# A change to a kernel

A Trainium2 kernel in raw Bass. Each change is traced through the code before it is run; then its result is given, and at the end why.

## The inputs

From the reference program:

~~~python
D_MODEL = 1024
BATCH = 1
SEQ = 512
DEPTH = 2
GRID_W = 64
CTX_LEN = 256
HEAD_DIM = 64
NA_HEADS = 4
NA_ROWS = 8
NA_COLS = 16
MLA_HEADS = 4
MLA_Q_LORA = 256
MLA_KV_LORA = 192
MLA_NOPE = 64
MLA_ROPE = 32
MLA_V = 64
SG_GROUPS = 4
SG_CHUNK = 128
SG_WIDTH = 256
GQA_HEADS = 4
GQA_KV_HEADS = 2
N_BRANCH = 4
BRANCH_WIDTH = 256
FFN_DIM = 2816
CONV_WIDTH = 3
Q_BLOCK = 128
ROPE_THETA = 10000.0
EPS = 1e-6
NEG_INF = -1e30
NA_IN = 3 * NA_HEADS * HEAD_DIM
MLA_IN = MLA_Q_LORA + MLA_KV_LORA + MLA_ROPE
SG_IN = 2 * SG_WIDTH
GQA_IN = (GQA_HEADS + 2 * GQA_KV_HEADS) * HEAD_DIM
IN_WIDTH = NA_IN + MLA_IN + SG_IN + GQA_IN
kernel_name = "hybrid_natten_mla_gmlp_gqa_diffusion_block"
~~~

The reference program's inputs, by name, type and shape:

~~~text
x: float32 [1, 512, 1024]
c: float32 [1, 1024]
ctx: float32 [1, 256, 1024]
c_ctx: float32 [1024]
w_ada: float32 [2, 1024, 6144]
b_ada: float32 [2, 6144]
w_in: float32 [2, 1024, 2272]
na_q_norm: float32 [2, 64]
na_k_norm: float32 [2, 64]
na_rpb: float32 [2, 4, 15, 31]
mla_cq_norm: float32 [2, 256]
mla_ckv_norm: float32 [2, 192]
mla_w_uq: float32 [2, 256, 384]
mla_w_ukv: float32 [2, 192, 512]
mla_q_norm: float32 [2, 96]
mla_k_norm: float32 [2, 96]
sg_v_norm: float32 [2, 256]
sg_w_s: float32 [2, 4, 128, 128]
sg_b_s: float32 [2, 4, 128]
gqa_q_norm: float32 [2, 64]
gqa_k_norm: float32 [2, 64]
w_branch: float32 [2, 4, 256, 1024]
w_gate: float32 [2, 4, 1024, 1024]
b_gate: float32 [2, 4, 1024]
w_out: float32 [2, 1024, 1024]
w_up: float32 [2, 1024, 5632]
conv_w: float32 [2, 3, 5632]
conv_b: float32 [2, 5632]
w_down: float32 [2, 2816, 1024]
~~~

## The kernel

This version passes the check below. Parts that the changes do not touch are left out, as marked.

~~~python
from contextlib import ExitStack
import concourse.bass as bass
from concourse import mybir
F32 = mybir.dt.float32
F32R = mybir.dt.float32r
ALU = mybir.AluOpType
ACT = mybir.ActivationFunctionType
AX = mybir.AxisListType
P = 128
D = 1024
KT = D // P
SEQ, CTX = 512, 256
T = SEQ + CTX
DEPTH = 2
# ... lines 15 to 18 left out
GROUPS = (8, 8, 6)
# ... lines 20 to 32 left out
N_BLOCKS = DEPTH * B_LAYER
ADA_T = 6 * KT
ADA_1 = 2 * KT
C_NAQ, C_NAK, C_GQ, C_GK, C_MQ, C_MK, C_CQ, C_CKV, C_MK2, C_BG = 0, 1, 2, 3, 4, 5, 6, 8, 10, 11
# ... lines 37 to 42 stand in the diff
ROT_MLA = [(i // 16) * 16 + (i + 8) % 16 for i in range(32)]
ROT_GQA = [(i + 16) % 32 for i in range(32)]
SIGNALS = """
# ... lines 46 to 52 stand in the diff
br_copy gate_sig gate_mul gate_add y_hi y_lo out_add
up_lin up_tap up_conv up_act up_mul up_hi up_lo down_add""".split()
class Base:
    def __init__(self):
# ... lines 57 to 74 left out
        self.kind, self.pair, self.heads, self.q0, self.keys, self.table = kind, pair, heads, q0, keys, table
# ... lines 76 to 100 left out
    return sum(x.stores for x in us[:u])
def groups_before(us, u):
    return sum(len(x.groups) for x in us[:u])
# ... lines 104 to 115 left out
    def __init__(self, name, visit, w, last=True, rows=P):
        self.name, self.visit, self.w, self.last, self.rows = name, visit, w, last, rows
def in_tiles(l):
    w = width(l)
    return [Tile("ckv0", 0, T), Tile("ckv1", 1, T, rows=96), Tile("gk", 2, T), Tile("cq0", 3, w), Tile("cq1", 4, w),
            Tile("gq0", 5, w), Tile("gq1", 6, w), Tile("uk0", 7, T, last=False), Tile("uk1", 7, T), Tile("nk0", 8, T),
            Tile("nk1", 9, T), Tile("uq0", 12, w, last=False), Tile("uq1", 12, w), Tile("nq0", 13, w),
            Tile("nq1", 14, w), Tile("uq2", 15, w, last=False), Tile("uq3", 15, w)]
# ... lines 124 to 127 left out
    def __init__(self, to, src, rows, w, gain, idx=0, rope=None, z=None):
        self.to, self.src, self.rows, self.w, self.gain, self.idx, self.rope = to, src, rows, w, gain, idx, rope
        self.z = len(src) if z is None else z
def items(l):
    w = width(l)
    at = {x.name: t for t, x in enumerate(in_tiles(l))}
    def mk(h):
        return Item("mk", [(at["uk%d" % h], 0, P, M_64)], (0, P), T, C_MK2, 2 * h, z=2)
    def mq(h):
        return Item("mq", [(at["uq%d" % h], 0, P, M_MLA)], (0, P), w, C_MQ, h, rope=2)
    def gq(t):
        return Item("gq", [(at["gq%d" % t], 0, P, M_64)], (0, P), w, C_GQ, t, rope=0)
    def nq(t):
        return Item("nq", [(at["nq%d" % t], 0, P, M_64)], (0, P), w, C_NAQ, t, z=len(segs(w)))
    def nk(t):
        return Item("nk", [(at["nk%d" % t], 0, P, M_64)], (0, P), T, C_NAK, t, z=2)
    return [Item("ckv", [(at["ckv0"], 0, P, M_192), (at["ckv1"], 0, HD, M_192)], (0, P), T, C_CKV),
            Item("kr", [(at["ckv1"], 64, 96, M_MLA)], (64, 96), T, C_MK, rope=2),
            Item("gk", [(at["gk"], 0, P, M_64)], (0, P), T, C_GK, 0, rope=0),
            Item("cq", [(at["cq0"], 0, P, M_256), (at["cq1"], 0, P, M_256)], (0, P), w, C_CQ),
            gq(0), gq(1), mk(0), mk(1), nk(0), nk(1), mq(0), mq(1), nq(0), nq(1), mq(2), mq(3)]
def events():
    g, s = (lambda t: ("gemm", t)), (lambda i: ("stat", i))
# ... lines 151 to 156 stand in the diff
    return max(i for i, x in enumerate(its) if any(src[0] == t for src in x.src))
# ... lines 158 to 164 stand in the diff
                sg_lo=2)
def att_counts(l):
    us = units(l)
    n, g, tables = len(us), groups_before(us, len(us)), sum(x.table is not None for x in us)
    return dict(scores=n, s_max=n, s_exp=2 * n, s_rinv=n, s_tr=g, s_pt=copies_before(us, n, False),
                s_pu=copies_before(us, n, True), s_pv=n, s_out=n, s_mul=n, s_hi=stores_before(us, n),
                s_lo=stores_before(us, n), s_tab=2 * tables, s_top=tables)
def norm_counts():
    return dict(sq=KT + 2, sq_sum=KT - 1, out_half=2, ss=2, y0=2, y_sq=2, newton=4, norm_u=2 * KT, norm_hi=2 * KT,
                norm_lo=2 * KT)
def first_norm_counts():
    return dict(sq=KT, y0=1, y_sq=1, newton=2, norm_u=2 * KT, norm_hi=2 * KT, norm_lo=2 * KT)
# ... lines 177 to 181 left out
    return next(b for b, (j0, j1) in enumerate(SHIFT_BATCHES) if j < j1)
# ... lines 183 to 187 left out
    return dict(up_lin=2 * n, up_tap=(2 * len(segs(w)) - 1) * 2 * n, up_conv=2 * n, up_act=n, up_mul=n, up_hi=n,
                up_lo=n)
def hybrid_backbone_kernel(nc, x_in, cc_in, cb_in, w_ada, w_mod, w_all, par, sg_gain, sg_ws, sg_bs, bias_na, mask_na,
# ... lines 191 to 193 left out
    with es:
        def sb(name, shape, dt=F32):
            return es.enter_context(nc.sbuf_tensor(name, shape, dt))
        def sem(name):
            return es.enter_context(nc.semaphore(name))
        XY = sb("XY", [P, KT * T])
        H_hi, H_lo = sb("H_hi", [P, KT, T], F32R), sb("H_lo", [P, KT, T], F32R)
        f_at = -(-nc.sbuf_base // 32) * 32
        F_hi, F_lo = sb("F_hi", [P, KT, T], F32R), sb("F_lo", [P, KT, T], F32R)
        FA = nc.alloc_sbuf_tensor_at("FA", [P, 2 * KT, T], F32, offset=f_at)
# ... lines 204 to 214 stand in the diff
        X3 = XY[:, :].rearrange("p (k t) -> p k t", k=KT)
        TAB = XY[:, 0:NHEAD * NAW].rearrange("p (h n) -> p h n", h=NHEAD)
        SGG, MASK = SGX[:, 0:256], SGX[:, 0:NAW]
        SGW = SGX[:, 256:768].rearrange("p (h n) -> p h n", h=NHEAD)
        SGB = SGX[:, 768:1024].rearrange("p (h n) -> p h n", h=2)
        TMA = TM[:, :, :].rearrange("p a t -> p (a t)")
        PB = [[XY[:, 3840 + T * i:3840 + T * (i + 1)] for i in range(2)], [XY[:, 5376:5376 + T], TM[:, 4, :]]]
# ... lines 222 to 227 stand in the diff
        CCZ = TT[:, 2 * P:2 * P + 32 * KT].rearrange("p (k m) -> p k m", k=KT)
        SH_SUM = TT[:, 5 * P:5 * P + 2]
        Y0, RT = [XY[:, 3840:3840 + T], XY[:, 5376:5376 + T]], XY[:, 3840 + T:3840 + 2 * T]
        RAW = [TM[:, 2, :], TM[:, 3, :], XY[:, 2 * T:3 * T], XY[:, 3 * T:4 * T]]
# ... lines 232 to 252 left out
        def pair(i, w=T):
            return PS[:, 1024 * i:1024 * i + w]
# ... lines 255 to 303 left out
        S = {n: sem(n) for n in SIGNALS}
# ... lines 305 to 330 left out
        def _(sp):
# ... lines 332 to 362 left out
            last = KT * (DEPTH * len(GROUPS) - 1) + 2 * (DEPTH - 1)
            for m in range(KT):
                sp.wait_ge(S["down_add"], last + m + 1)
# ... lines 366 to 368 left out
        def _(pool):
# ... lines 370 to 396 left out
            pool.dma_start(MT[:, :, :], mats_in).then_inc(S["const_loaded"], 16)
# ... lines 398 to 401 left out
            for l in range(DEPTH):
# ... lines 403 to 415 left out
                for f in (F_hi, F_lo):
                    nc.gpsimd.memset(f[HD:P, 3, :].bitcast(F32), 0.0).then_inc(S["f_zero"], 1)
# ... lines 418 to 444 left out
        def _(pe):
# ... lines 446 to 448 left out
            def mm(o, lhsT, rhs, start, stop):
                return nc.tensor.matmul(o, lhsT, rhs, start=start, stop=stop)
# ... lines 451 to 453 left out
            def gemm(pi, w, slot, terms):
# ... lines 455 to 467 left out
            def two_early_tiles(w, b, p):
                n_hi, n_lo = base["norm_hi"] - 2 * KT, base["norm_lo"] - 2 * KT
                for h, (s0, sn) in enumerate(halves(w)):
                    lag = KT if h == 0 else 3
                    for step in range(KT + lag):
                        for t, k in ((0, step), (1, step - lag)):
# ... lines 474 to 477 left out
                            if t == 0:
                                pe.wait_ge(S["norm_hi"], n_hi + KT * h + k + 1)
                                pe.wait_ge(S["norm_lo"], n_lo + KT * h + k + 1)
# ... lines 481 to 500 left out
            def shift_columns(j):
                b = shift_batch(j)
                pe.wait_ge(S["sh_row"], j + 1)
                pe.wait_ge(S["newton"], 1)
                wait(pe, "sh_add", 2 * (b - 1))
                n = 2 * (j - SHIFT_BATCHES[b][0])
                mm(bank(6 + b % 2)[:, n:n + 2], SH_ROW[j % 2], SH_SUM, True, True).then_inc(S["sh_tr"], 1)
# ... lines 508 to 511 left out
            def eighth_square(w, h):
                (s0, sn), b = halves(w)[h], base["sq"] - norm_counts()["sq"]
                pe.wait_ge(S["sq"], b + KT + 2 * h)
                mm(stat_at(w, h), MT[:, M_ONE, :], SQ[1][:, s0:s0 + sn], False, True).then_inc(S["ss"], 1)
            def first_norm():
                pe.wait_ge(S["const_loaded"], 16)
                for k in range(KT):
                    pe.wait_ge(S["sq"], k + 1)
# ... lines 520 to 531 left out
                for step in range(KT + 2):
                    for t, k in ((1, step - 2), (0, step)):
# ... lines 534 to 537 left out
                        if t == 0:
                            pe.wait_ge(S["norm_hi"], 2 * k + 2)
                            pe.wait_ge(S["norm_lo"], 2 * k + 2)
                        ins = gemm_k(t, T, t, k, KT, H_hi, H_lo)
                        if k == KT - 1:
                            ins.then_inc(S["block_done"], 1)
                    if step < 2:
                        two_shifts(4 + 2 * step)
                    if step == 1:
# ... lines 547 to 563 stand in the diff
                def terms_of(x):
                    if x.name[:2] == "uk":
                        h = int(x.name[2])
                        return f_terms([P * h, 256 + P * h], 2)
# ... lines 568 to 571 left out
                def part(pi, w, slot, terms, k0, k1):
                    for k in range(k0, k1):
                        c, r, m, hi, lo = terms[k]
                        for s0, sn in segs(w):
                            for q, (x, y) in enumerate(((W_hi, hi), (W_hi, lo), (W_lo, hi))):
                                ins = mm(pair(pi)[0:m, s0:s0 + sn], x[0:r, slot, c:c + m], y[0:r, s0:s0 + sn],
# ... lines 578 to 582 left out
                def free_pair(p):
# ... lines 584 to 586 left out
                    t = next(t for t in range(len(tiles)) if turn(t) == p - 3)
                    pe.wait_ge(S["in_raw"], base["in_raw"] + t + 1)
                def value_tiles(due):
                    for p in NV_TURNS:
                        free_pair(p)
                    for g in range(2):
                        b = b0 + V_NV + g
                        have_block(b)
                        for m in range(2):
                            for kk in range(4):
                                k = 4 * g + kk
                                c = 256 * kk + P * m
                                for s0, sn in segs(T):
                                    for q, (x, y) in enumerate(((W_hi, H_hi), (W_hi, H_lo), (W_lo, H_hi))):
# ... lines 601 to 615 stand in the diff
                for what, t in events()[2:]:
                    if what == "stat":
                        due.append(t)
                        continue
                    if what == "values":
                        value_tiles(due)
                    elif what == "gates":
                        have_block(b0 + V_SU0)
                        free_pair(19)
                        with_statistics(19, Tile("su0", V_SU0, width(l)), H_TERMS, due)
                    else:
                        x = tiles[t]
                        have_block(b0 + x.visit)
                        if t >= 3:
                            free_pair(turn(t))
                        if x.name[0] == "u":
                            pe.wait_ge(S["in_lo"], base["in_lo"] + (2 if x.name[1] == "k" else 4))
                            pe.wait_ge(S["f_zero"], 2 * (l + 1))
                        with_statistics(turn(t), x, terms_of(x), due)
                    due = []
                def su_tile(pi, visit):
                    have_block(b0 + visit)
                    gemm(pi, width(l), (b0 + visit) % 2, H_TERMS).then_inc(S["block_done"], 1)
                def nv_transposes(at, tbs):
                    for n, (tb, m) in enumerate((tb, m) for tb in tbs for m in range(2)):
                        ins = nc.tensor.transpose(PS[:, at + P * n:at + P * n + P], NVF[m][:, P * tb:P * tb + P],
                                                  MT[:, M_ID, :])
                    ins.then_inc(S["nv_tr"], 1)
                pe.wait_ge(S["in_raw"], base["in_raw"] + 17)
                for g in range(4):
                    b = b0 + V_TOK + g
# ... lines 647 to 653 stand in the diff
                            k = 2 * g + kk
                            th, tl = (x[:, k, P * tb:P * tb + P] for x in (H_hi, H_lo))
                            n = 384 if P * tb < width(l) else P
                            wh, wl = (x[:, b % 2, 384 * kk:384 * kk + n] for x in (W_hi, W_lo))
                            mm(bank(tb)[:, 0:n], th, wh, k == 0, False)
                            mm(bank(tb)[:, 0:n], tl, wh, False, False)
                            ins = mm(bank(tb)[:, 0:n], th, wl, False, k == KT - 1)
                    ins.then_inc(S["block_done"], 1)
                    if g == 0:
                        pe.wait_ge(S["newton"], base["newton"] + 2 * len(its) - 1)
# ... lines 664 to 695 left out
            def attention(l):
# ... lines 697 to 720 left out
                def my_bank(*turn):
                    t = turns.index(turn)
                    if t >= 2:
                        what, u, g = turns[t - 2]
# ... lines 725 to 760 left out
                pe.wait_ge(S["rope_step"], base["rope_step"] + 3 * sum(x.rope is not None for x in items(l)))
# ... lines 762 to 777 left out
            def merge(l, ph):
                w, b0 = width(l), done[0]
                def branches(i, u, b):
                    have_block(i * 10 + b)
                    for r in range(NBR):
                        wait(pe, "br_copy", i * 8 + (base["br_copy"] + NBR * u + r - 1))
                        gemm(2 + r % 2, w, b % 2, f_terms([256 * r, 256 * r + P], 2 * r)).then_inc(
                            S["sub_gemm" if r < NBR - 1 else "block_done"], 1)
                def gate(i, u, r, b):
                    have_block(i * 10 + b)
                    wait(pe, "gate_sig", i * 8 + (base["gate_sig"] + NBR * u + r - 1))
                    gemm(r % 2, w, b % 2, H_TERMS).then_inc(S["block_done"], 1)
# ... lines 790 to 806 left out
            def out_tiles(w, k_tiles, free, made, pair_read, tail=False):
# ... lines 808 to 820 left out
                def body(i, _):
                    for u in range(2):
# ... lines 823 to 826 left out
                        gemm(u, w, (b0 + u) % 2, f_terms([P * k for k in range(k_tiles)], 0)).then_inc(
# ... lines 828 to 848 left out
            def ffn(l):
                w = width(l)
                for g, n in enumerate(GROUPS):
# ... lines 852 to 854 left out
                    def body(i, _):
                        for u in range(4):
# ... lines 857 to 862 left out
                            gemm((u + 2) % 4, w, (b0 + u) % 2, H_TERMS).then_inc(S["block_done"], 1)
# ... lines 864 to 886 left out
        def _(act):
            base = Base()
            done = [0]
            def op(o, i, func, **kw):
                return nc.scalar.activation(o, i, func, **kw)
            def split_hi(b, slot, n_loads):
                act.wait_ge(w_loaded[slot], n_loads)
                op(W_hi[:, slot, :], W_st[:, slot, :], ACT.Copy).then_inc(S["w_hi"], 1)
            def used(i, per, b, stop=False):
                act.wait_ge(S["block_done"], i * per + (b + 1))
                if not stop:
                    split_hi(None, b % 2, i * (8 * per) + 16 * ((b + 2) // 2 + 1))
            def square_of_x(k):
                act.wait_ge(x_loaded[k // 2], 16)
                wait(act, "sq_pass", k - 1)
                op(SQ[k % 2], X3[:, k, :], ACT.Square).then_inc(S["sq"], 1)
            def shift_row(j):
                act.wait_ge(S["ada_used"], j + 1)
                wait(act, "sh_tr", j - 1)
                op(SH_ROW[j % 2], bank(4 + j % 2)[:, 0:P], ACT.Copy).then_inc(S["sh_row"], 1)
            def root(w, h):
                s0, sn = halves(w)[h]
                act.wait_ge(S["ss"], base["ss"] + h + 1)
                op(NY0[:, s0:s0 + sn], stat_at(w, h), ACT.Abs_reciprocal_sqrt, bias=EPSB).then_inc(S["y0"], 1)
                act.wait_ge(S["y0"], base["y0"] + h + 1)
                op(NRT[:, s0:s0 + sn], NY0[:, s0:s0 + sn], ACT.Square).then_inc(S["y_sq"], 1)
            def high(w, h, k, sh):
                s0, sn = halves(w)[h]
                act.wait_ge(S["norm_u"], base["norm_u"] + KT * h + k + 1)
                op(H_hi[:, k, s0:s0 + sn], NU[k % 3][:, s0:s0 + sn], ACT.Identity,
                   bias=MOD[:, stream(s0), sh + k:sh + k + 1]).then_inc(S["norm_hi"], 1)
            def load_root_table():
                op(SM[:, 57:58], EPSB, ACT.Abs_reciprocal_sqrt)
            def first_norm():
                for k in range(KT):
# ... lines 922 to 927 stand in the diff
                op(NRT, NY0, ACT.Square).then_inc(S["y_sq"], 1)
                split_hi(0, 0, 16)
                for j in range(2):
# ... lines 931 to 934 left out
                for k in range(KT):
                    for h, (s0, sn) in enumerate(halves(T)):
                        act.wait_ge(S["norm_u"], 2 * k + h + 1)
                        act.wait_ge(S["sh_add"], 2 * shift_batch(k) + 2)
                        op(H_hi[:, k, s0:s0 + sn], NU[k % 3][:, s0:s0 + sn], ACT.Identity,
                           bias=MOD[:, stream(s0), SH1 + k:SH1 + k + 1]).then_inc(S["norm_hi"], 1)
# ... lines 941 to 944 left out
            def in_stage(l, ph):
                begin(act, ph, "pe", "dve")
                wait(act, "x_spilled", 16 * l)
                tiles, its, b0, w = in_tiles(l), items(l), done[0], width(l)
                subs = n_hi = 0
                def square(t):
# ... lines 951 to 956 stand in the diff
                    nonlocal n_hi
                    for q, (tile, s0, s1, _) in enumerate(its[i].src):
                        n_hi += 1
                        act.wait_ge(S["in_zn"], base["in_zn"] + z_after(its, i - 1) + q + 1)
                        op(F_hi[s0:s1, 1 + n_hi, 0:its[i].w], RAW[tile % 4][s0:s1, 0:its[i].w], ACT.Copy
                           ).then_inc(S["in_hi"], 1)
                later = behind_root = None
                for what, t in events():
                    if what == "values":
                        used(0, 0, b0 + V_NV)
                        act.wait_ge(S["block_done"], b0 + V_NV + 2)
                        for m in range(2):
                            v = pair(NV_TURNS[m] % 3)
                            op(colmajor(NVF[m][:, 0:SEQ]), rowmajor(v[:, 0:SEQ]), ACT.Copy).then_inc(S["nv_copy"], 1)
                            op(NVF[m][:, SEQ:T], v[:, SEQ:T], ACT.Copy).then_inc(S["nv_copy"], 1)
                            if m == 0:
                                used(0, 0, b0 + V_NV + 1)
                        continue
                    if what == "gates":
                        act.wait_ge(S["block_done"], b0 + V_SU0 + 1)
                        act.wait_ge(S["in_zn"], base["in_zn"] + z_after(its, 13))
                        op(SU[:, 0, 0:w], pair(1, w), ACT.Copy).then_inc(S["sg_u"], 1)
                        used(0, 0, b0 + V_SU0)
# ... lines 980 to 986 stand in the diff
                            act.wait_ge(S["block_done"], b0 + x.visit + 1)
                        else:
                            subs += 1
                            act.wait_ge(S["sub_gemm"], base["sub_gemm"] + subs)
                        if t >= 4:
                            act.wait_ge(S["in_zn"], base["in_zn"] + z_after(its, last_item(its, t - 4)))
                        if t - 4 in split:
                            act.wait_ge(S["in_lo"], base["in_lo"] + split.index(t - 4) + 1)
                        op(RAW[t % 4][0:x.rows, 0:x.w], pair(turn(t) % 3)[0:x.rows, 0:x.w], ACT.Copy
                           ).then_inc(S["in_raw"], 1)
                        act.wait_ge(S["in_raw"], base["in_raw"] + t + 1)
                        if x.name == "uq3" and l:
                            behind_root = t
                        elif x.name in ("gq1", "nq1") and not split_first:
                            used(0, 0, b0 + x.visit)
# ... lines 1002 to 1009 left out
                        if x.name == "gq1":
                            act.wait_ge(S["rope_step"], base["rope_step"] + 3)
                            for h in range(1, NHEAD):
                                op(MK[h][64:96, :], MK[0][64:96, :], ACT.Copy).then_inc(S["kr_copy"], 1)
                        continue
                    it = its[t]
                    r0, r1 = it.rows
                    act.wait_ge(S["ss"], base["ss"] + t + 1)
                    y, r = Y0[t % 2][r0:r1, 0:it.w], RT[r0:r1, 0:it.w]
                    wait(act, "newton", base["newton"] + 2 * (t - 1) if t >= 2 else 0)
                    op(y, pair(3)[r0:r1, 0:it.w], ACT.Abs_reciprocal_sqrt, bias=EPSB[r0:r1, :]
                       ).then_inc(S["y0"], 1)
                    act.wait_ge(S["y0"], base["y0"] + t + 1)
                    if t:
                        act.wait_ge(S["in_zn"], base["in_zn"] + z_after(its, t - 1))
                    op(r, y, ACT.Square).then_inc(S["y_sq"], 1)
                    if it.to == "cq" and l:
                        later = t
                    elif it.to in ("cq", "ckv"):
                        compressed_hi(t)
                    if behind_root is not None:
                        square(behind_root)
                        used(0, 0, b0 + tiles[behind_root].visit)
                        behind_root = None
                def store_nv(n, tbs):
                    act.wait_ge(S["nv_tr"], base["nv_tr"] + n + 1)
                    op(NV[:, tbs[0]:tbs[1], :].rearrange("p a b -> p (a b)"),
                       PS[:, 3072:3072 + 256 * (tbs[1] - tbs[0])], ACT.Copy).then_inc(S["nv_store"], 1)
                used(0, 0, b0 + V_TOK)
                store_nv(0, (0, 4))
                used(0, 0, b0 + V_TOK + 1)
                used(0, 0, b0 + V_TOK + 2)
                store_nv(1, (4, 6))
                act.wait_ge(S["block_done"], b0 + V_TOK + 4)
                op(GV[:, :, :], BANKS[:, :, 0:P], ACT.Copy).then_inc(S["tok_copy"], 1)
                act.wait_ge(S["in_zn"], base["in_zn"] + z_after(its, 99))
                op(SV[:, 0:w // P, :], BANKS[:, 0:w // P, P:P + 256], ACT.Gelu_apprx_tanh).then_inc(S["tok_copy"], 1)
                op(SU[:, 0, 0:w], SU[:, 0, 0:w], ACT.Gelu_apprx_tanh).then_inc(S["sg_act"], 1)
                used(0, 0, b0 + V_TOK + 3)
# ... lines 1049 to 1057 left out
                op(SU[:, 1, 0:w], pair(3, w), ACT.Gelu_apprx_tanh).then_inc(S["sg_u"], 1)
                act.wait_ge(S["block_done"], b0 + V_MV + 1)
                op(MV[:, :, :].rearrange("p a b -> p (a b)"), PS[:, 1536:3072], ACT.Copy).then_inc(S["tok_copy"], 1)
                done[0] = b0 + B_IN
            def attention(l):
# ... lines 1063 to 1070 left out
                def store_hi(u):
                    act.wait_ge(S["s_mul"], base["s_mul"] + u + 1)
                    for o, x in f_pairs(F_hi, us[u], OUT[:, 0:P]):
                        op(o, x, ACT.Copy).then_inc(S["s_hi"], 1)
                def copy_pt(u, g):
# ... lines 1076 to 1078 left out
                    op(PT[u % 2][:, P * first:P * stop], bank(6 + turns.index(("tr", u, g)) % 2)[:, 0:P * (stop - first)],
                       ACT.Copy).then_inc(S["s_pt"], 1)
                exp(0, 0)
                exp(0, 1)
                for u in range(len(us)):
# ... lines 1084 to 1103 left out
                    if u == 0:
                        for g in range(2):
                            act.wait_ge(S["sg_o"], base["sg_o"] + g + 1)
                            op(F_hi[:, 4 + g, 0:w], SU[:, g, 0:w], ACT.Copy).then_inc(S["sg_hi"], 1)
# ... lines 1108 to 1113 left out
            def merge(l, ph):
# ... lines 1115 to 1120 left out
                def split_y(k):
                    act.wait_ge(S["gate_add"], base["gate_add"] + 3 * (k + 1))
                    op(F_hi[:, k, 0:w], X3[:, k, 0:w], ACT.Copy).then_inc(S["y_hi"], 1)
                def copies(i, u, b):
                    for r in range(NBR):
# ... lines 1126 to 1131 left out
                        op(BR[:, r, 0:w], pair(2 + r % 2, w), ACT.Copy).then_inc(S["br_copy"], 1)
# ... lines 1133 to 1166 left out
            def out_tiles(w, name, last_phase=False, tail=None, reloads=0):
                b0 = done[0]
                def body(i, final):
                    for u in range(2):
# ... lines 1171 to 1173 left out
                        if tail is not None:
                            act.wait_ge(S[name], i * 2 + (base[name] + u + 1))
                            wait(act, "sq_sum", 0 if first(i) else i * 2 + (base["sq_sum"] + u - 1))
                            op(SQ[u][:, 0:w], XY[:, bass.ds(i * (2 * T) + u * T, w)], ACT.Square).then_inc(S["sq"], 1)
# ... lines 1178 to 1185 left out
                def square(t, h):
# ... lines 1187 to 1189 left out
                    op(SQ[t % 2][:, s0:s0 + sn], X3[:, t, s0:s0 + sn], ACT.Square).then_inc(S["sq"], 1)
# ... lines 1191 to 1210 left out
            def ffn(l, ph):
                w = width(l)
                for g, n in enumerate(GROUPS):
                    begin(act, ph + 2 * g, "pe", "dve")
                    b0, t0 = done[0], sum(GROUPS[:g])
                    def body(i, _):
                        for u in range(4):
# ... lines 1218 to 1224 left out
                            if gate:
# ... lines 1226 to 1228 left out
                                op(F_hi[:, bass.ds(i * 2 + s, 1), 0:w].rearrange("p a t -> p (a t)"), UA[:, s, 0:w],
                                   ACT.Copy).then_inc(S["up_hi"], 1)
# ... lines 1231 to 1235 left out
                    last = g == len(GROUPS) - 1
# ... lines 1237 to 1262 left out
        def _(dve):
# ... lines 1264 to 1269 left out
            def sub(o, a, hi):
                return tt(o, a, hi.bitcast(F32), ALU.subtract)
            def split_lo(slot, n_hi):
                dve.wait_ge(S["w_hi"], n_hi)
                sub(W_lo[:, slot, :], W_st[:, slot, :], W_hi[:, slot, :]).then_inc(S["w_lo"], 1)
            def used(i, per, b, stop=False):
                dve.wait_ge(S["block_done"], i * per + (b + 1))
                if not stop:
                    split_lo(b % 2, i * per + (b + 3))
            def newton(r0, r1, w, n, ss, y, t):
                m, y, t = pair(3)[r0:r1, 0:w], y[r0:r1, 0:w], t[r0:r1, 0:w]
                b = base["newton"] + 2 * n
                dve.wait_ge(S["y_sq"], base["y_sq"] + n + 1)
                dve.wait_ge(S["ss"], ss)
                stt(t, m, EPS, t, ALU.add, ALU.mult).then_inc(S["newton"], 1)
                dve.wait_ge(S["newton"], b + 1)
                stt(t, t, -3.0, y, ALU.add, ALU.mult).then_inc(S["newton"], 1)
                dve.wait_ge(S["newton"], b + 2)
# ... lines 1288 to 1329 left out
            def root(w, h):
# ... lines 1331 to 1333 left out
                dve.wait_ge(S["ss"], base["ss"] + h + 1)
                dve.wait_ge(S["y_sq"], base["y_sq"] + h + 1)
                stt(t, m, EPS, t, ALU.add, ALU.mult).then_inc(S["newton"], 1)
                dve.wait_ge(S["newton"], b + 1)
                stt(t, t, -3.0, y, ALU.add, ALU.mult).then_inc(S["newton"], 1)
                dve.wait_ge(S["newton"], b + 2)
            def product(w, h, k, sc):
                s0, sn = halves(w)[h]
                if k >= 3:
                    dve.wait_ge(S["norm_lo"], base["norm_lo"] + KT * h + k - 2)
                stt(NU[k % 3][:, s0:s0 + sn], X3[:, k, s0:s0 + sn], MOD[:, stream(s0), sc + k:sc + k + 1],
                    NRT[:, s0:s0 + sn], ALU.mult, ALU.mult).then_inc(S["norm_u"], 1)
            def low(w, h, k, sh):
                s0, sn = halves(w)[h]
                dve.wait_ge(S["norm_hi"], base["norm_hi"] + KT * h + k + 1)
                stt(H_lo[:, k, s0:s0 + sn], NU[k % 3][:, s0:s0 + sn], MOD[:, stream(s0), sh + k:sh + k + 1],
                    H_hi[:, k, s0:s0 + sn].bitcast(F32), ALU.add, ALU.subtract).then_inc(S["norm_lo"], 1)
            def first_norm():
                for j in range(5):
                    scale_sums(j)
                dve.wait_ge(S["const_loaded"], 16)
# ... lines 1355 to 1360 left out
                dve.wait_ge(S["y_sq"], 1)
                stt(NRT, m, EPS, NRT, ALU.add, ALU.mult).then_inc(S["newton"], 1)
                dve.wait_ge(S["newton"], 1)
                stt(NRT, NRT, -3.0, NY0, ALU.add, ALU.mult).then_inc(S["newton"], 1)
                dve.wait_ge(S["newton"], 2)
                scale_sums(7)
                scales(0, KT)
                def product(k):
                    wait(dve, "norm_lo", 2 * (k - 2))
                    for s0, sn in halves(T):
                        stt(NU[k % 3][:, s0:s0 + sn], X3[:, k, s0:s0 + sn],
                            MOD[:, stream(s0), SC1 + k:SC1 + k + 1], NRT[:, s0:s0 + sn], ALU.mult, ALU.mult
                            ).then_inc(S["norm_u"], 1)
                def low(k):
                    for h, (s0, sn) in enumerate(halves(T)):
                        dve.wait_ge(S["norm_hi"], 2 * k + h + 1)
                        stt(H_lo[:, k, s0:s0 + sn], NU[k % 3][:, s0:s0 + sn],
                            MOD[:, stream(s0), SH1 + k:SH1 + k + 1], H_hi[:, k, s0:s0 + sn].bitcast(F32),
                            ALU.add, ALU.subtract).then_inc(S["norm_lo"], 1)
# ... lines 1380 to 1397 left out
            def in_stage(l, ph):
                begin(dve, ph, "pe", "act")
                tiles, its, b0, w = in_tiles(l), items(l), done[0], width(l)
                z = n_lo = n_rope = 0
                def compressed_lo(i):
                    nonlocal n_lo
                    for tile, s0, s1, _ in its[i].src:
                        n_lo += 1
# ... lines 1406 to 1411 stand in the diff
                            dve.wait_ge(S["sq"], base["sq"] + t + 1)
                            r, n = it.src[1][2], it.w
# ... lines 1414 to 1425 stand in the diff
                        continue
                    if what == "gates":
                        used(0, 0, b0 + V_SU0)
# ... lines 1429 to 1436 stand in the diff
                        continue
                    it = its[t]
                    r0, r1 = it.rows
                    newton(r0, r1, it.w, t, base["ss"] + t + 1, Y0[t % 2], RT)
                    for q, (tile, s0, s1, _) in enumerate(it.src):
                        src, d = RAW[tile % 4], dest(it) if it.to not in ("mk", "cq", "ckv") else None
                        gain = PAR[s0:s1, it.gain + q:it.gain + q + 1]
                        if it.to in ("cq", "ckv"):
                            stt(src[s0:s1, 0:it.w], src[s0:s1, 0:it.w], gain, RT[s0:s1, 0:it.w], ALU.mult, ALU.mult
                                ).then_inc(S["in_zn"], 1)
                            z += 1
                        elif it.to in ("nq", "nk"):
                            stt(colmajor(d[:, 0:SEQ]), rowmajor(src[r0:r1, 0:SEQ]), gain, rowmajor(RT[r0:r1, 0:SEQ]),
# ... lines 1450 to 1505 left out
            def attention(l):
# ... lines 1507 to 1544 left out
                def store_lo(u):
                    dve.wait_ge(S["s_hi"], base["s_hi"] + stores_before(us, u + 1))
                    for (lo, x), (hi, _) in zip(f_pairs(F_lo, us[u], OUT[:, 0:P]),
                                                f_pairs(F_hi, us[u], OUT[:, 0:P])):
                        sub(lo, x, hi).then_inc(S["s_lo"], 1)
                maximum(0)
                maximum(1)
                for u in range(len(us)):
# ... lines 1553 to 1564 left out
                    if u == 0:
                        for g in range(2):
                            dve.wait_ge(S["sg_hi"], base["sg_hi"] + g + 1)
                            sub(F_lo[:, 4 + g, 0:w], SU[:, g, 0:w], F_hi[:, 4 + g, 0:w]).then_inc(S["sg_lo"], 1)
# ... lines 1569 to 1575 left out
            def merge(l, ph):
# ... lines 1577 to 1596 left out
                def split_y(k):
                    dve.wait_ge(S["y_hi"], base["y_hi"] + k + 1)
                    sub(F_lo[:, k, 0:w], X3[:, k, 0:w], F_hi[:, k, 0:w]).then_inc(S["y_lo"], 1)
# ... lines 1600 to 1637 left out
            def out_tiles(w, gate, name, last_phase=False, tail=None, reloads=0):
                b0 = done[0]
                def body(i, final):
                    for u in range(2):
# ... lines 1642 to 1654 left out
                        if tail is not None and u == 0 and not first(i):
                            dve.wait_ge(S["sq"], i * 2 + (base["sq"] + 1))
                            dve.wait_ge(S["sq_sum"], i * 2 + (base["sq_sum"] - 1))
                            tt(TT[:, 0:w], TT[:, 0:w], SQ[0][:, 0:w], ALU.add).then_inc(S["sq_sum"], 1)
                        if tail is not None and u == 1:
                            dve.wait_ge(S["sq"], i * 2 + (base["sq"] + 2))
                            if first(i):
                                tt(TT[:, 0:w], SQ[0][:, 0:w], SQ[1][:, 0:w], ALU.add).then_inc(S["sq_sum"], 1)
                            else:
                                dve.wait_ge(S["sq_sum"], i * 2 + base["sq_sum"])
                                tt(TT[:, 0:w], TT[:, 0:w], SQ[1][:, 0:w], ALU.add).then_inc(S["sq_sum"], 1)
# ... lines 1666 to 1683 left out
                def seventh_square(h):
                    s0, sn = halves(w)[h]
                    dve.wait_ge(S["sq"], base["sq"] + KT - 1 + 2 * h)
                    dve.wait_ge(S["sq_sum"], base["sq_sum"] + KT - 3)
                    tt(TT[:, s0:s0 + sn], TT[:, s0:s0 + sn], SQ[0][:, s0:s0 + sn], ALU.add).then_inc(S["sq_sum"], 1)
# ... lines 1689 to 1715 left out
            def ffn(l, ph):
                w = width(l)
                taps = 2 * len(segs(w)) - 1
                for g, n in enumerate(GROUPS):
                    begin(dve, ph + 2 * g, "pe", "act")
                    b0, t0 = done[0], sum(GROUPS[:g])
                    def body(i, _):
                        for u in range(4):
# ... lines 1724 to 1740 left out
                            if gate:
# ... lines 1742 to 1748 left out
                                sub(fl, UA[:, s, 0:w], fh).then_inc(S["up_lo"], 1)
# ... lines 1750 to 1754 left out
                    last = g == len(GROUPS) - 1
# ... lines 1756 to 1777 left out
def kernel(**inputs):
# ... lines 1779 to 1800 left out
    kc, kr = np.arange(384) // 8, np.arange(384) % 8
# ... lines 1802 to 1866 left out
    for e, (first, dim, rows) in enumerate(((0, HD, P), (64, 32, 96))):
# ... lines 1868 to 1887 left out
~~~

## The check

Each version is built for the chip and then run in the instruction-level simulator with its race detector on. The run must end, and the outputs must be finite and agree with the reference within bounds. A version can fail by a data race, a semaphore race, a deadlock, NaN or inf, wrong values, a read of memory that it has not written, or a refusal by the build. The simulator fills memory that was never written with NaN and refuses most reads of bytes that still belong to an earlier tile. The race detector takes semaphore waits and drains, with what follows from them, as order. Queue order serves between TensorE's matmuls and transposes, except in the row-tile case below; on another engine it does not order a compute instruction's write after an earlier compute instruction's read, whatever the distance. It also counts as data races, when nothing orders them, two engines on one PSUM bank and 32-partition quadrant, reads included; two matmuls from different row tiles of one tiling mode into one bank and quadrant; and two Pool instructions in which different Q7 cores both read or both write the same 16 partitions, the cores being counted from each operand's start partition. A wait on an engine's compute instruction covers its earlier compute instructions. Most reads of SBUF or PSUM bytes last written under another tensor's name are refused, padding included.

## Change 1, to the kernel above

~~~diff
--- before.py
+++ after.py
@@ -37,6 +37,7 @@
 C_W0, C_W1, C_W2, C_CB = (C_BG + NBR * KT + 2 * FFN_T * i for i in range(4))
 N_PAR = C_CB + 2 * FFN_T
 M_ONE, M_256, M_192, M_64, M_MLA, M_ID = range(6)
+ROUNDED = (M_64, M_MLA)
 SH1, SC1, G1, SH2, SC2, G2 = (KT * i for i in range(6))
 PH_ADA, PH_NORM1, PH_IN, PH_MERGE, PH_OUT, PH_NORM2, PH_FFN = range(7)
 PHASES = PH_FFN + 2 * len(GROUPS)
@@ -46,7 +47,7 @@
 w_hi w_lo block_done sub_gemm out_half phase_pe phase_act phase_dve
 ada_used sq_pass cc_zero sh_sum sh_row sh_tr sh_add scale_acc mod_step silu_c cc_loaded par_loaded rope_loaded const_loaded sg_loaded bias_loaded mask_loaded mask_step
 adab_loaded eps_set cb_silu mod_acc mod_fold sq_sum x_head x_reloaded x_spilled out_stored
-sq sq_pair ss y0 newton f_zero norm_u norm_hi norm_lo
+sq sq_lo mats_r sq_pair ss y0 newton f_zero norm_u norm_hi norm_lo
 in_raw y_sq in_zn in_hi in_lo rope_shuf rope_step kr_copy nv_copy nv_tr nv_store tok_copy
 scores s_cross s_tab s_top s_max s_exp s_rinv s_tr s_pt s_pu s_pv s_out s_mul s_hi s_lo
 sg_u sg_act sg_sq sg_y0 sg_step sg_vn sg_mix sg_add sg_o sg_hi sg_lo
@@ -151,6 +152,8 @@
     return [g(0), g(1), s(0), g(2), s(1), g(3), s(2), g(4), s(3), g(5), s(4), g(6), g(7), g(8), s(5), s(6), g(9),
             s(7), g(10), s(8), s(9), ("values", 0), g(11), g(12), s(10), s(11), g(13), s(12), g(14), g(15), g(16),
             s(13), s(14), ("gates", 0), s(15)]
+def two_passes(l, it):
+    return len(it.src) == 1
 def z_after(its, i):
     return sum(x.z for x in its[:i + 1])
 def last_item(its, t):
@@ -158,7 +161,8 @@
 def in_counts(l):
     its = items(l)
     n_rope = sum(i.rope is not None for i in its)
-    return dict(sq=len(in_tiles(l)), sq_pair=sum(len(i.src) == 2 for i in its), ss=len(its), y0=len(its), y_sq=len(its), newton=2 * len(its),
+    return dict(sq=len(in_tiles(l)), sq_pair=sum(len(i.src) == 2 for i in its),
+                sq_lo=sum(two_passes(l, i) for i in its), ss=len(its), y0=len(its), y_sq=len(its), newton=2 * len(its),
                 in_raw=len(in_tiles(l)), in_zn=sum(i.z for i in its), in_hi=4, in_lo=4, rope_shuf=n_rope,
                 rope_step=3 * n_rope, kr_copy=3, sub_gemm=3, nv_copy=4, nv_tr=2, nv_store=2, tok_copy=3, sg_u=2, sg_act=1,
                 sg_sq=width(l) // P, sg_y0=1, sg_step=4, sg_vn=width(l) // P, sg_mix=2, sg_add=2, sg_o=2, sg_hi=2,
@@ -204,11 +208,14 @@
         W_st = sb("W_st", [P, 2, BW])
         W_hi, W_lo = sb("W_hi", [P, 2, BW], F32R), sb("W_lo", [P, 2, BW], F32R)
         RA = sb("RA", [P, 7680])
+        tm_at = -(-nc.sbuf_base // 32) * 32
         TM = sb("TM", [P, 5, T])
+        TMR = nc.alloc_sbuf_tensor_at("TMR", [P, 2, T], F32R, offset=tm_at)
         PAR, MOD = sb("PAR", [P, N_PAR]), sb("MOD", [P, 2, ADA_T + ADA_1])
         CC, ADAB = sb("CC", [P, KT, 2]), sb("ADAB", [P, DEPTH * ADA_T])
         SGX = sb("SGX", [P, 1024])
         MT = sb("MT", [P, 6, P])
+        MTR = sb("MTR", [P, len(ROUNDED), P], F32R)
         ROPE = sb("ROPE", [P, 4, SEQ])
         SM = sb("SM", [P, 64])
         PS = es.enter_context(nc.psum_tensor("PS", [P, 4096], F32))
@@ -222,6 +229,7 @@
         PT = [TMA[:, 2 * T * i:2 * T * (i + 1)] for i in range(2)]
         OUT, OUT_R = XY[:, 3584:3840], XY[:, 3712:3840]
         SQ, TT = [TM[:, 0, :], TM[:, 1, :]], TM[:, 4, :]
+        SQ_HI, SQ_LO = [F_lo[:, i, :] for i in range(2)], [TMR[:, i, :] for i in range(2)]
         NY0, NRT = TM[:, 2, :], TM[:, 3, :]
         NU = [SQ[0], SQ[1], NY0]
         SH_ROW = [TT[:, P * i:P * i + P] for i in range(2)]
@@ -547,17 +555,26 @@
                         end(pe, "pe")
                         end(pe, "pe")
                 base.advance(**first_norm_counts())
-            def statistic(its, i):
+            def statistic(l, its, i):
                 it = its[i]
                 tile, _, _, mat = it.src[0]
                 if len(it.src) == 2:
                     pe.wait_ge(S["sq_pair"], base["sq_pair"] + sum(len(x.src) == 2 for x in its[:i]) + 1)
                 else:
                     pe.wait_ge(S["sq"], base["sq"] + tile + 1)
+                if two_passes(l, it):
+                    pe.wait_ge(S["sq_lo"], base["sq_lo"] + sum(two_passes(l, x) for x in its[:i]) + 1)
+                    if not l:
+                        pe.wait_ge(S["mats_r"], len(ROUNDED))
                 wait(pe, "newton", base["newton"] + 2 * i - 1 if i else 0)
                 r = 96 if it.to == "kr" else P
                 for s0, sn in segs(it.w):
-                    ins = mm(pair(3)[:, s0:s0 + sn], MT[0:r, mat, :], SQ[tile % 2][0:r, s0:s0 + sn], True, True)
+                    if two_passes(l, it):
+                        m = MTR[0:r, ROUNDED.index(mat), :]
+                        mm(pair(3)[:, s0:s0 + sn], m, SQ_HI[tile % 2][0:r, s0:s0 + sn], True, False)
+                        ins = mm(pair(3)[:, s0:s0 + sn], m, SQ_LO[tile % 2][0:r, s0:s0 + sn], False, True)
+                    else:
+                        ins = mm(pair(3)[:, s0:s0 + sn], MT[0:r, mat, :], SQ[tile % 2][0:r, s0:s0 + sn], True, True)
                 ins.then_inc(S["ss"], 1)
             def in_stage(l, ph):
                 tiles, its, b0 = in_tiles(l), items(l), done[0]
@@ -601,15 +618,16 @@
                                         ins = mm(pair(NV_TURNS[m] % 3)[:, s0:s0 + sn], x[:, b % 2, c:c + P],
                                                  y[:, k, s0:s0 + sn], k == 0 and q == 0, k == KT - 1 and q == 2)
                                 if due and (g, m, kk) in ((0, 0, 2), (0, 1, 3)):
-                                    statistic(its, due.pop(0))
+                                    statistic(l, its, due.pop(0))
                         ins.then_inc(S["block_done"], 1)
                 def with_statistics(p, x, terms, due):
                     k = 0
                     for n, i in enumerate(due):
-                        stop = (2 if len(due) == 2 else 4 if len(its[i].src) == 2 else 3) if n == 0 else 6
+                        stop = ((3 if len(due) == 2 else 7) if two_passes(l, its[i]) else
+                                (2 if len(due) == 2 else 4 if len(its[i].src) == 2 else 3)) if n == 0 else 7
                         part(p % 3, x.w, (b0 + x.visit) % 2, terms, k, stop)
                         k = stop
-                        statistic(its, i)
+                        statistic(l, its, i)
                     part(p % 3, x.w, (b0 + x.visit) % 2, terms, k, len(terms)).then_inc(
                         S["block_done" if x.last else "sub_gemm"], 1)
                 due = []
@@ -647,7 +665,7 @@
                     have_block(b)
                     for tb in (4, 5, 0, 1, 2, 3):
                         if g == 0 and tb == 0:
-                            statistic(its, len(its) - 1)
+                            statistic(l, its, len(its) - 1)
                         if g == 0 and tb == 2:
                             pe.wait_ge(S["sg_u"], base["sg_u"] + 1)
                         for kk in range(2):
@@ -922,6 +940,9 @@
                     square_of_x(k)
                 act.wait_ge(S["eps_set"], 1)
                 load_root_table()
+                act.wait_ge(S["const_loaded"], 16)
+                for m in range(len(ROUNDED)):
+                    op(MTR[:, m, :], MT[:, ROUNDED[m], :], ACT.Copy).then_inc(S["mats_r"], 1)
                 act.wait_ge(S["sq_pass"], KT)
                 op(NY0, pair(3, T), ACT.Abs_reciprocal_sqrt, bias=EPSB).then_inc(S["y0"], 1)
                 act.wait_ge(S["y0"], 1)
@@ -951,6 +972,8 @@
                     if t >= 2:
                         act.wait_ge(S["ss"], base["ss"] + last_item(its, t - 2) + 1)
                     r, n = tiles[t].rows, tiles[t].w
+                    if any(two_passes(l, it) and it.src[0][0] == t for it in its):
+                        op(SQ_HI[t % 2][0:r, 0:n], RAW[t % 4][0:r, 0:n], ACT.Square)
                     op(SQ[t % 2][0:r, 0:n], RAW[t % 4][0:r, 0:n], ACT.Square).then_inc(S["sq"], 1)
                 split = [src[0] for it in its if it.to in ("cq", "ckv") for src in it.src]
                 def compressed_hi(i):
@@ -980,7 +1003,7 @@
                         continue
                     if what == "gemm":
                         x = tiles[t]
-                        split_first = t == 0 or l > 0 and x.name == "nq1"
+                        split_first = x.last and (t == 0 or True)
                         if split_first:
                             used(0, 0, b0 + x.visit)
                         elif x.last:
@@ -1406,6 +1429,13 @@
                         dve.wait_ge(S["in_hi"], base["in_hi"] + n_lo)
                         sub(F_lo[s0:s1, 1 + n_lo, 0:its[i].w], RAW[tile % 4][s0:s1, 0:its[i].w],
                             F_hi[s0:s1, 1 + n_lo, 0:its[i].w]).then_inc(S["in_lo"], 1)
+                def square_low(t):
+                    for it in its:
+                        if two_passes(l, it) and it.src[0][0] == t:
+                            dve.wait_ge(S["sq"], base["sq"] + t + 1)
+                            r, n = tiles[t].rows, it.w
+                            sub(SQ_LO[t % 2][0:r, 0:n], SQ[t % 2][0:r, 0:n], SQ_HI[t % 2][0:r, 0:n]
+                                ).then_inc(S["sq_lo"], 1)
                 def pair_of_squares(t):
                     for it in its:
                         if len(it.src) == 2 and it.src[1][0] == t:
@@ -1414,12 +1444,13 @@
                             s = SQ[(t - 1) % 2][0:r, 0:n]
                             tt(s, s, SQ[t % 2][0:r, 0:n], ALU.add).then_inc(S["sq_pair"], 1)
                 order, later = events(), None
+                nq1 = next(t for t, x in enumerate(tiles) if x.name == "nq1") if l else None
                 if l:
-                    nq1 = order.index(("gemm", next(t for t, x in enumerate(tiles) if x.name == "nq1")))
-                    order[nq1 - 1], order[nq1] = order[nq1], order[nq1 - 1]
                     uq3 = order.index(("gemm", len(tiles) - 1))
                     order[uq3], order[uq3 + 1] = order[uq3 + 1], order[uq3]
-                for what, t in order:
+                for e, (what, t) in enumerate(order):
+                    if l and order[e + 1:e + 2] == [("gemm", nq1)]:
+                        used(0, 0, b0 + tiles[nq1].visit)
                     if what == "values":
                         used(0, 0, b0 + V_NV)
                         used(0, 0, b0 + V_NV + 1)
@@ -1429,8 +1460,9 @@
                         continue
                     if what == "gemm":
                         pair_of_squares(t)
-                        if tiles[t].last:
+                        if tiles[t].last and t != nq1:
                             used(0, 0, b0 + tiles[t].visit)
+                        square_low(t)
                         if later is not None:
                             compressed_lo(later)
                             later = None
~~~

### Trace

1. Inventory, in diff order.
- `ROUNDED = (M_64, M_MLA)`, and new semaphores `sq_lo` and `mats_r`.
- `two_passes(l, it)` is true for one-source items. `in_counts` gains `sq_lo`.
- `TMR` is F32R [P,2,T] laid over the first two slots of `TM`. `MTR` is a new F32R [P,2,P].
- `SQ_HI` is `F_lo[:, 0]` and `F_lo[:, 1]`. `SQ_LO` is `TMR[:, 0]` and `TMR[:, 1]`, the bytes of `SQ[0]` and `SQ[1]`.
- `statistic` takes `l`, waits on `sq_lo` and `mats_r`, and issues two matmuls per segment for single-source items. `with_statistics` has new stop values.
- ScalarE `first_norm` writes `MTR`, and `square` writes `SQ_HI` before `SQ`.
- `split_first` becomes `x.last and (t == 0 or True)`.
- VectorE gains `square_low`, moves the nq1 `used`, and calls `square_low(t)` after `used`.

2. Which items and tiles take two passes? `items` has 16 entries. Only ckv (tiles 0, 1) and cq (tiles 3, 4) have two sources. Item kr has the single source `(at["ckv1"], 64, 96, M_MLA)`, so tile 1 is both the second half of ckv and the sole source of kr. Single-source matrices are M_64 and M_MLA only, both in `ROUNDED`, so `ROUNDED.index(mat)` is defined. The count is 14 `sq_lo` increments per layer. The tiles are distinct and `square_low` increments once for each, so `in_counts` agrees. PE counts single-source items by item order and VectorE by tile order. Item order by tile is 1, 2, 5, 6, then uk0=7, uk1=8, nk0=9, nk1=10, uq0=11, uq1=12, nq0=13, nq1=14, uq2=15, uq3=16, which is ascending, so the counts match.

3. Matrices: ScalarE writes `MTR` after `const_loaded` 16 and increments `mats_r` twice. PE waits for 2 when `l == 0`, and layer 1 follows on the same queue. Operand pairs are F32R with F32R. Accumulation is True,False then False,True over the same columns, with no other matmul between them. That closes.

4. `F_lo` slots 0 and 1: do they collide with the compressed low parts? `compressed_lo` writes `1 + n_lo`, so slots 2 to 5, and `f_zero` touches slot 3. `begin(act, ph, "pe", "dve")` stands before the stage. How `FA` is used there is left out, so nothing is concluded about it.

5. `SQ_HI` and `SQ` are written by consecutive ScalarE instructions, and the `sq` increment on the second covers the first. Reuse by tile 3 waits for `ss` through `last_item(its, 1)`, which is kr, index 1, hence `ss` base+2. That statistic waited on `sq_lo`, so the reads are over. This closes.

6. Now VectorE at event gemm 1, layer 0. Printed sequence:
- `pair_of_squares(1)` waits `sq` ≥ base+2, sets `r = 64`, then issues `tt(s, s, SQ[t % 2][0:r, 0:n], ALU.add)`. It reads TM slot 1 rows 0:64.
- `used(0, 0, b0+1)` waits `block_done` ≥ b0+2 and `w_hi` ≥ b0+4, then does a `sub` into `W_lo[:, 1]`.
- `square_low(1)` waits `sq` ≥ base+2, then does `sub(SQ_LO[1][0:96], SQ[1][0:96], SQ_HI[1][0:96])`. It writes the same bytes, rows 0:96.

Does anything make the later write wait for the earlier read by `tt`? `sq_pair` is the only increment on `tt`, and VectorE never waits for it here. `block_done` b0+2 comes from the second early tile, which PE finishes before statistic 0. `w_hi` b0+4 is the ScalarE split of block 3, made at gemm 1 by `used` before the RAW copy, with no wait on `sq_pair`. The staging load of block 3 depends at most on the splits of block 1, which precede `tt`. So the read and the later write on VectorE have only queue order. The check does not count that as order between a read and a later write off TensorE. The Trainium skill's page on VectorE also says the DRAIN is not a data-visibility fence. This is a data race, rows 0:64 of TM slot 1.

7. Does the same occur at cq1, tile 4? No single-source item names tile 4, so `square_low(4)` issues nothing. Only tile 1 is exposed.

8. In-place `square_low` itself: one instruction with equal input and output addresses, element by element, and both inputs ready by `sq`. Its input `SQ` was last written under `TM`, the name it is read by. PE reads `TMR`, last written under `TMR`. Names are consistent.

9. ScalarE `split_first` is now true for every last tile. For uq3 (t = 16, visit 15, last) in layer 1 the code runs `used(0, 0, b0 + 15)` before the RAW copy. Then `if x.name == "uq3" and l: behind_root = t`. At the next statistic comes
`square(behind_root)` followed by `used(0, 0, b0 + tiles[behind_root].visit)`, with no condition on `split_first`. Was this balanced before? Earlier uq3 was not split first, as the condition named only t == 0 or nq1, so `used` ran once there. Now it runs twice for block b0+15.

10. Consequence of that second call: `split_hi` waits on `block_done` b0+16 and a load count already met, then writes `W_hi[:, slot, :]` again from `W_st` and increments `w_hi` again. By then VectorE may be reading that `W_hi` slot for `W_lo`, and PE may read it for block b0+17. Once `W_lo` is done a new load may enter `W_st`. No wait orders the extra write after those reads. From there `w_hi` is one ahead, so VectorE's `split_lo` can start on a slot before ScalarE has split it. That is a second unordered access and a later risk of wrong weights.

11. Statistic pacing: `with_statistics` stops of 3 and 7 stay within 8 terms for H tiles. For u tiles `f_terms` gives a shorter list; whether one has a due item needs care. g(7) carries none and g(8) none, while g(11) and g(12) follow: `due` holds statistic 9 at "values", taken there, so g(11) has none. g(15) and g(16) have none, and the one at g(6) is an H tile. Stops of 7 are therefore not applied to the short lists.

12. VectorE nq1: `used` is moved before the preceding event and skipped at the tile with `t != nq1`. ScalarE splits nq1 before its RAW copy, so no cycle is visible.

13. Weighing: the tile 1 write after read on VectorE comes in layer 0 and is unordered on every schedule. The duplicate uq3 split in layer 1 adds unordered writes to `W_hi` and a miscount. Both point the same way, with the layer 0 one met first. The forecast is a data race.

Verdict before the run: it fails with a data race (chance of passing: 4 in 100).

### Result

The version failed with a data race.

~~~text
RaceCondition: Single-core race (core 0)
WRITE(TMR_50) without proper synchronization with prior op READ(TM) which is DVE instruction #88, but this WRITE is only synchronized with DVE instructions through #86.
Prior Instruction I-14558 : DVE TensorTensor wait:S[sq]>=10 out=[dt.float32@TM_set:[[3840, 64], [1, 768]]] in=[dt.float32@TM_set:[[3840, 64], [1, 768]], dt.float32@TM_set+768:[[3840, 64], [1, 768]]] op=AluOpType.add  update:S[sq_pair]++1
Current Instruction I-14563 : DVE TensorTensor wait:S[sq]>=10 out=[dt.float32r@TMR_50_set+768:[[1536, 96], [1, 768]]] in=[dt.float32@TM_set+768:[[3840, 96], [1, 768]], dt.float32@F_lo_set+768:[[6144, 96], [1, 768]]] op=AluOpType.subtract  update:S[sq_lo]++1
~~~

## Trying a fix

Step 6 found this fault. `WRITE(TMR_50)` at +768 on 96 rows, I-14563, is `square_low(1)`; the TM+768 read of 64 rows, I-14558, is the `tt`, DVE #88, covered only through #86. `square_low` must wait for its `sq_pair`. Step 9's double `used` for uq3 needs mending too.

~~~diff
--- before.py
+++ after.py
@@ -1053,5 +1053,4 @@
                     if behind_root is not None:
                         square(behind_root)
-                        used(0, 0, b0 + tiles[behind_root].visit)
                         behind_root = None
                 def store_nv(n, tbs):
@@ -1433,4 +1432,6 @@
                     for it in its:
                         if two_passes(l, it) and it.src[0][0] == t:
+                            n_pair = sum(len(x.src) == 2 and x.src[1][0] <= t for x in its)
+                            dve.wait_ge(S["sq_pair"], base["sq_pair"] + n_pair)
                             dve.wait_ge(S["sq"], base["sq"] + t + 1)
                             r, n = tiles[t].rows, it.w
~~~

For tile 1 the wait asks for base plus 1, which the `tt` issued before it supplies, so the write follows the completed read and no cycle arises. Later tiles ask for sums already issued. With the second uq3 call gone, ScalarE splits once per block and `w_hi` matches VectorE. The remaining risk is in left-out lines: the other branch after the RAW copy, and how `FA` is used over `F_lo` slots 0 and 1. Chance of passing: 83 in 100.

The patched version failed with a data race.

~~~text
RaceCondition: Single-core race (core 0)
WRITE(FA_49) without proper synchronization with prior op READ(F_lo) which is PE instruction #901, but this WRITE is only synchronized with PE instructions through #882.
Prior Instruction I-1646 :  PE Matmult wait:S[newton]>=31 out=[dt.float32@PS_set+3072:[[4096, 128], [1, 512]]] in=[dt.float32r@F_lo_set:[[6144, 128], [1, 512]], dt.float32r@MTR_set+128:[[256, 128], [1, 128]]] start_tensor_calc=True stop_tensor_calc=False tile_size=(128, 128) tile_position=(0, 0) 
[cut]
~~~

### A second try, on top of the first

The first fault is gone; one that it hid shows. The PE matmul #901 waits `newton` 31 = 2 + 2 * 15 - 1, so it is statistic 15, mq3, reading `SQ_HI[0]` of tile 16 in `F_lo` slot 0. The message is cut before the writer's text. Counting back, 12 token matmuls and the last term's 6 put #882 at the end of statistic 14, so the `FA` write is likely VectorE's result for item 14, mq2, made after `ss` of 14. The new `SQ_HI` placement set it off. A wait would not save the value if that write comes first, so tile 16 is given other bytes. `F_lo` slot 5 held cq's low part, last read by uq3's gemm, whose `block_done` ScalarE awaits before this square. Other tiles keep their slots.

~~~diff
--- before.py
+++ after.py
@@ -230,5 +230,7 @@
         OUT, OUT_R = XY[:, 3584:3840], XY[:, 3712:3840]
         SQ, TT = [TM[:, 0, :], TM[:, 1, :]], TM[:, 4, :]
-        SQ_HI, SQ_LO = [F_lo[:, i, :] for i in range(2)], [TMR[:, i, :] for i in range(2)]
+        last_in = len(in_tiles(0)) - 1
+        SQ_HI = [F_lo[:, 5 if i == last_in else i % 2, :] for i in range(last_in + 1)]
+        SQ_LO = [TMR[:, i, :] for i in range(2)]
         NY0, NRT = TM[:, 2, :], TM[:, 3, :]
         NU = [SQ[0], SQ[1], NY0]
@@ -572,5 +574,5 @@
                     if two_passes(l, it):
                         m = MTR[0:r, ROUNDED.index(mat), :]
-                        mm(pair(3)[:, s0:s0 + sn], m, SQ_HI[tile % 2][0:r, s0:s0 + sn], True, False)
+                        mm(pair(3)[:, s0:s0 + sn], m, SQ_HI[tile][0:r, s0:s0 + sn], True, False)
                         ins = mm(pair(3)[:, s0:s0 + sn], m, SQ_LO[tile % 2][0:r, s0:s0 + sn], False, True)
                     else:
@@ -974,5 +976,5 @@
                     r, n = tiles[t].rows, tiles[t].w
                     if any(two_passes(l, it) and it.src[0][0] == t for it in its):
-                        op(SQ_HI[t % 2][0:r, 0:n], RAW[t % 4][0:r, 0:n], ACT.Square)
+                        op(SQ_HI[t][0:r, 0:n], RAW[t % 4][0:r, 0:n], ACT.Square)
                     op(SQ[t % 2][0:r, 0:n], RAW[t % 4][0:r, 0:n], ACT.Square).then_inc(S["sq"], 1)
                 split = [src[0] for it in its if it.to in ("cq", "ckv") for src in it.src]
@@ -1436,5 +1438,5 @@
                             dve.wait_ge(S["sq"], base["sq"] + t + 1)
                             r, n = tiles[t].rows, it.w
-                            sub(SQ_LO[t % 2][0:r, 0:n], SQ[t % 2][0:r, 0:n], SQ_HI[t % 2][0:r, 0:n]
+                            sub(SQ_LO[t % 2][0:r, 0:n], SQ[t % 2][0:r, 0:n], SQ_HI[t][0:r, 0:n]
                                 ).then_inc(S["sq_lo"], 1)
                 def pair_of_squares(t):
~~~

Slot 5 is free once uq3's gemm has ended, and the next printed writer of it, VectorE's store for `sg_lo`, comes after that engine has waited for the `ss` of statistic 15. No count or allocation changes. The risk is that `FA` views are left out: a result of item 13 or 14 or an activation may lie over slot 5, or an earlier result may lie in slots 0 and 1. Passing is somewhat more likely than not. Chance of passing: 66 in 100.

The patched version passed the check.

The pass confirms the three repairs together; none was run alone, nor on a chip. For the check the patch cures both faults. The `sq_pair` wait is more than needed at the 13 one-source tiles other than kr's. Tile 16's high part moves and nothing of the change is given up. That mq2 wrote over slot 0, that `FA` leaves slot 5 free, and that uq3's gemm reads it last, were guesses at left-out lines.

## Why change 1 failed

Two rules decide. By the check's text, queue order off TensorE does not order a write after an earlier read, and a wait on ScalarE's `sq` does not cover VectorE's `tt`. In the old kernel the next writer of the slot after that `tt` was ScalarE, behind `ss`, and that behind `sq_pair`.

The second fault was hidden by the first. A buffer laid over bytes that another view also uses must be free from its write to its last read. `FA` spans `F_hi` and `F_lo`, and one of its writes was not ordered after statistic 15's read of `F_lo` slot 0. Before the change no square lay in `F_lo`, so no statistic read it. The writer's name rests on the count and on left-out lines.

For the first pair a chip is likely unharmed: the Trainium skill's VectorE page measures stale same-engine read-after-write, and the engine takes its queue in strict FIFO with the weight `sub` in between. This pair is a write after a read, so the verdict is an inference from the queue order.

On a chip. Only the checker objects to this; by the code and the pages no harm to the result on a chip follows (not run).

The trace in hindsight. Step 6 decided the first run. It cites the DRAIN warning, which the page measures for read-after-write only, and its remark on the staging load of block 3 rested on left-out lines.

Step 4 left the use of `FA` open, and the second message arose there.

Step 11 is incomplete: at "values" `due` holds statistics 8 and 9, and both are taken there. Step 12 is loosely worded: the guard `t != nq1` skips `used` at the tile t == nq1, and the step's account of the move holds.

The duplicate uq3 `used` of steps 9 and 10 is tested by neither message. The patched version removes that call, so its failure alone was not run.

To carry over. When a new write on an engine other than TensorE is laid over a buffer that an earlier instruction of that engine reads, check that a wait or an explicit drain, directly or through other waits, orders the write after that read, especially for a tile shared by two items. A wait on the producer's semaphore covers the read only where the producer's own increment comes after it. When a buffer borrows bytes that another view also covers, check each writer through that view up to the buffer's last read.
